# A change to a kernel

A Trainium2 kernel in raw Bass for eight cores. Each change is traced through the code before it is run; then its result is given, and at the end why.

## The inputs

From the reference program:

~~~python
D_MODEL = 1024
BATCH = 8
SEQ = 2048
DEPTH = 1
DEC_BATCH = 128
DEC_SEQ = 1
EXPAND = 2
D_MIX = EXPAND * D_MODEL
W_A = D_MIX // 2
W_B = D_MIX - W_A
CONV_WIDTH = 31
B_HEADS = 8
B_HEAD_DIM = W_B // B_HEADS
CHUNK = 128
D_IN = 3 * W_A + 3 * W_B
EPS = 1e-6
def setup_inputs(seed: int = 0) -> dict:
    key = jax.random.key(seed)
    ks = jax.random.split(key, 16)
    f32 = jnp.float32
    x_prompt = jax.random.normal(ks[0], (BATCH, SEQ, D_MODEL), f32)
    x_sample = jax.random.normal(ks[1], (DEC_BATCH, DEC_SEQ, D_MODEL), f32)
    state_conv = 0.5 * jax.random.normal(ks[2], (DEPTH, DEC_BATCH, CONV_WIDTH - 1, W_A), f32)
    norm_g = 1.0 + 0.01 * jax.random.normal(ks[3], (DEPTH, D_MODEL), f32)
    w_in = jax.random.normal(ks[4], (DEPTH, D_MODEL, D_IN), f32) * D_MODEL ** -0.5
    conv_w = jax.random.normal(ks[5], (DEPTH, CONV_WIDTH, W_A), f32) * CONV_WIDTH ** -0.5
    conv_b = 0.01 * jax.random.normal(ks[6], (DEPTH, W_A), f32)
    a_ln_g = 1.0 + 0.01 * jax.random.normal(ks[7], (DEPTH, W_A), f32)
    a_ln_b = 0.01 * jax.random.normal(ks[8], (DEPTH, W_A), f32)
    b_ln_g = 1.0 + 0.01 * jax.random.normal(ks[9], (DEPTH, W_B), f32)
    b_ln_b = 0.01 * jax.random.normal(ks[10], (DEPTH, W_B), f32)
    w_s = jax.random.normal(ks[11], (DEPTH, B_HEADS, CHUNK, CHUNK), f32) * CHUNK ** -0.5
    b_s = 1.0 + 0.01 * jax.random.normal(ks[12], (DEPTH, B_HEADS, CHUNK), f32)
    w_out = jax.random.normal(ks[13], (DEPTH, D_MIX, D_MODEL), f32) * (0.5 * D_MIX ** -0.5)
    final_g = 1.0 + 0.01 * jax.random.normal(ks[14], (D_MODEL,), f32)
    return {"x_prompt": x_prompt, "x_sample": x_sample, "state_conv": state_conv,
            "norm_g": norm_g, "w_in": w_in, "conv_w": conv_w, "conv_b": conv_b,
            "a_ln_g": a_ln_g, "a_ln_b": a_ln_b, "b_ln_g": b_ln_g, "b_ln_b": b_ln_b,
            "w_s": w_s, "b_s": b_s, "w_out": w_out, "final_g": final_g}
~~~

## The kernel

This version passes the check below. Parts that the changes do not touch are left out, as marked.

~~~python
import numpy as np
from contextlib import ExitStack
import concourse.bass as bass
import concourse.mybir as mybir
from concourse.bass_utils import run_bass_kernel_spmd
F32 = mybir.dt.float32
BF16 = mybir.dt.bfloat16
AF = mybir.ActivationFunctionType
ALU = mybir.AluOpType
AX = mybir.AxisListType
D = 1024
DIN = 6144
CW = 31
EPS = 1e-6
N_CORES = 8
SEQ = 2048
NS = 16
NTOK = SEQ + NS
PH = 16
# ... lines 20 to 22 left out
class Pairs:
    def __init__(self, tiles):
# ... lines 25 to 27 left out
        self.of = {}
    def take(self, eng, key, *release):
        i = self.n % len(self.tiles)
        self.n += 1
        for sem, value in self.held[i]:
            eng.wait_ge(sem, value)
        self.held[i] = [release[j:j + 2] for j in range(0, len(release), 2)]
        self.of[key] = self.tiles[i]
        return self.tiles[i]
V_PE = [0, 1, 2, 3, 4, 5, 6, 7, 8, 9, 16, 10, 15, 11, 12, 13, 14]
V_ORDER = [0, 1, 2, 3, 4, 5, 6, 7, 8, 9, 10, 15, 16, 11, 12, 13, 14]
O_PE = [0, 1, 2, 3, 4, 5, 6, 7, 16, 8, 9, 10, 11, 12, 13, 14, 15]
O_ORDER = [0, 1, 2, 3, 4, 5, 6, 7, 8, 9, 16, 10, 11, 12, 13, 14, 15]
# ... lines 41 to 47 stand in the diff
def bf16_of(tile):
    return tile[:].bitcast(BF16)
def tile_of(n):
    return n * 128, (128 if n < 16 else NS)
def build_program():
# ... lines 53 to 66 left out
    fgB_d = din("fgB", [128, D])
# ... lines 68 to 70 left out
    y_d = dout("y", [SEQ, D])
# ... lines 72 to 77 left out
    with es:
        base = 8320
        place = {"at": base}
        def at(name, off, shape, dt):
            return nc.alloc_sbuf_tensor_at("s_" + name, list(shape), dt, offset=off)
# ... lines 83 to 87 left out
        def new(name, shape, dt=F32):
            n = 4 if dt == F32 else 2
            for s in shape[1:]:
                n *= s
            return at(name, region(n), shape, dt)
        def sem(name):
            return es.enter_context(nc.semaphore(name))
        r_xt = base
        xT = new("xT", [128, 8, NTOK], BF16)
        r2 = region(34816)
        r3 = region(32768)
        mixA = new("mixA", [128, 8, NTOK], BF16)
        r5 = region(33024)
        ring = new("ring", [128, 4, 8, 256], BF16)
        tb = region(12288)
        rl = region(4096)
        Cm = new("Cm", [128, 8, 128])
        wsT = new("wsT", [128, 8, 128], BF16)
        aS = new("aS", [NS, D])
        ident = new("ident", [128, 128], BF16)
        ones = new("ones", [128, 128], BF16)
        vec = new("vec", [128, 56])
        M8 = new("M8", [128, 8])
        mhalf = new("mhalf", [128, 16])
        coef = new("coef", [128, 16])
        sel = new("sel", [128, 4, 16], BF16)
        vnT = new("vnT", [128, 8, NS])
        slS = new("slS", [128, 8, NS], BF16)
        yt = new("yt", [128, 2, 8, 128], BF16)
        smx = new("smx", [128, 51])
# ... lines 118 to 124 stand in the diff
        vhat = at("vhat", r2, [128, 16, D], BF16)
        wst = at("wst", r3, [128, 4, 2048], F32)
        st = at("st", r3, [120, 2, D], F32)
        cw30 = at("cw30", r3 + 8192, [120, D], F32)
        prod = at("prod", r3 + 12288, [120, 4, D], BF16)
        Y = at("Y", r3, [128, 8, PH, 128], BF16)
        WO = at("WO", r3, [128, 16, D], BF16)
        T = at("T", r5, [128, 2, 8, 8, LAGS], BF16)
# ... lines 133 to 139 stand in the diff
        mixB = at("mixB", r5, [128, 8, NTOK], BF16)
        xh = at("xh", tb, [128, 4, D], BF16)
        junk = at("junk", tb + 8192, [128, D], BF16)
# ... lines 143 to 151 left out
        aS4 = at("aS4", r3 + 31744, [128, 256], F32)
        vhatS = at("vhatS", tb + 8192, [NS, D], BF16)
        tS = at("tS", rl, [NS, D], F32)
# ... lines 155 to 160 stand in the diff
        ng, alg, alb, blg, blb, ws00, bs0 = (vec[:, 8 * i:8 * i + 8] for i in range(7))
        xss, xms, xr = smx[:, 0:17], smx[:, 17:34], smx[:, 34:51]
        vbn = smv[:, 0:204].rearrange("p (t k) -> p t k", k=12)
        vmv = smv[:, 204:238].rearrange("p (t k) -> p t k", k=2)
        vr, vnb = smv[:, 238:255], smv[:, 255:272]
        lbn = sml[:, 0:192].rearrange("p (t k) -> p t k", k=12)
# ... lines 167 to 173 stand in the diff
        d_ws = sem("d_ws")
        d_bs = sem("d_bs")
        d_xf = [sem("d_xf%d" % i) for i in range(8)]
# ... lines 177 to 197 left out
        d_yo = [sem("d_yo%d" % i) for i in range(4)]
# ... lines 199 to 208 left out
        pe_yts = sem("pe_yts")
        pe_o = sem("pe_o")
        pe_oh = sem("pe_oh")
        act_ss = sem("act_ss")
        act_xt = sem("act_xt")
        act_sg = sem("act_sg")
# ... lines 215 to 218 left out
        act_gb = sem("act_gb")
        act_nrm = sem("act_nrm")
        act_ln = sem("act_ln")
# ... lines 222 to 227 stand in the diff
        dve_xt = sem("dve_xt")
        dve_wc = sem("dve_wc")
        dve_cm = sem("dve_cm")
# ... lines 231 to 244 left out
        dve_mb = sem("dve_mb")
# ... lines 246 to 251 left out
        dve_slf = sem("dve_slf")
        dve_os = sem("dve_os")
        dve_ya = sem("dve_ya")
# ... lines 255 to 260 stand in the diff
        pool_x = sem("pool_x")
        pool_cs = sem("pool_cs")
# ... lines 263 to 266 left out
        pool_y = sem("pool_y")
        block = es.enter_context(nc.Block())
        @block.tensor
        def _(pe):
            def warm(n, i=3):
                for _ in range(n):
                    pe.matmul(out=pairs.tiles[i][:, 512:1024], lhsT=ones[:], rhs=ones[:, 0:1].broadcast_to([128, 512]),
                              start=True, stop=True)
            def x_transposes(p):
                col, n, t0, nt = PARTS[p]
                if nt == 2:
                    bk = bf16_of(pairs.take(pe, ("xt", p, 0), act_xt, p + 1, dve_xt, p + 1))
                    halves = [bk[:, 0:1024], bk[:, 1024:2048]]
                else:
                    halves = [bf16_of(pairs.take(pe, ("xt", p, 0), act_xt, p + 1)),
                              bf16_of(pairs.take(pe, ("xt", p, 1), dve_xt, p + 1))]
                if p == 0:
                    pe.wait_ge(pool_c, 2)
                for i in range(nt):
                    t = t0 + i
                    pe.wait_ge(dve_xh, t + 1)
                    for k in range(8):
                        c = (k % 4) * n + i * 128
                        ins = pe.transpose(out=halves[k // 4][:, c:c + 128], in_=xh[:, t % 4, k * 128:(k + 1) * 128],
                                           identity=ident[:])
                    ins.then_inc(pe_xt, 1)
            def x_transposes_sample():
                bk = bf16_of(pairs.take(pe, "xts", act_xt, 7))
                pe.wait_ge(dve_xh, 17)
                for k in range(8):
                    ins = pe.transpose(out=bk[:, k * 16:k * 16 + NS], in_=xh[0:NS, 0, k * 128:(k + 1) * 128],
                                       identity=ident[0:NS, 0:NS])
                ins.then_inc(pe_xt, 1)
            def feature_major(bk, s, col, n):
                for j in range(2):
                    for k in range(8):
                        ins = pe.matmul(out=bk[:, j * 512:j * 512 + n], lhsT=ring[:, s, k, j * 128:(j + 1) * 128],
                                        rhs=xT[:, k, col:col + n], start=(k == 0), stop=(k == 7))
                return ins
            def gate(s, p):
                i = G_ORDER.index((s, p))
                bk = pairs.take(pe, ("g", s, p), act_sg, i + 1)
                if p == 0:
                    pe.wait_ge(dve_wc, s + 1)
                if s == 0:
                    pe.wait_ge(act_xt, p + 1)
                    if p < 6:
                        pe.wait_ge(dve_xt, p + 1)
                feature_major(bk, s, PARTS[p][0], PARTS[p][1]).then_inc(pe_g, 1)
            def row_sums():
# ... lines 317 to 319 left out
                for half in range(2):
                    ins = pe.matmul(out=bk[:, half * 512:(half + 1) * 512], lhsT=ones[:],
                                    rhs=wsT[:, 4 * half:4 * half + 4, :].rearrange("p h t -> p (h t)"),
                                    start=True, stop=True)
                ins.then_inc(pe_rs, 1)
            def conv_in(c2, u):
# ... lines 326 to 333 left out
                if u == 8:
                    for k in range(8):
                        w = ring[:, s:s + 2, k, :] if c2 else vW2[:, :, k, :]
                        for j in range(4):
                            ins = pe.matmul(out=bk[32 * j:32 * j + NS, 0:128], lhsT=xT[:, k, SEQ:NTOK],
# ... lines 339 to 341 left out
                for j in range(2):
                    for k in range(8):
                        w = ring[:, s:s + 2, k, :] if c2 else vW2[:, :, k, :]
                        ins = pe.matmul(out=bk[:, j * 512:(j + 1) * 512], lhsT=xT[:, k, 2 * u + j:SEQ:PH], rhs=w,
                                        start=(k == 0), stop=(k == 7))
                ins.then_inc(pe_a, 1)
            def conv(c2, q):
# ... lines 349 to 354 left out
                for g in range(8):
                    for d in range(3):
                        ins = pe.matmul(out=bk[:, g * 128:(g + 1) * 128],
# ... lines 358 to 361 left out
            def v_tile(n):
                t = V_PE[n]
                if t == 16:
                    bk = pairs.take(pe, ("v", t), act_raw, 1)
                    for k in range(8):
                        for j in range(4):
                            w = ring[:, 2 + j, k, :] if j < 2 else vW2[:, j - 2, k, :]
                            ins = pe.matmul(out=bk[32 * j:32 * j + NS, 0:256], lhsT=xT[:, k, SEQ:NTOK], rhs=w,
                                            start=(k == 0), stop=(k == 7))
                    ins.then_inc(pe_v, 1)
# ... lines 372 to 378 left out
                for half in range(2):
                    for k in range(8):
                        w = ring[:, 2:4, k, :] if half == 0 else vW2[:, :, k, :]
                        ins = pe.matmul(out=bk[0:P, half * 512:(half + 1) * 512], lhsT=xT[:, k, col:col + P], rhs=w,
                                        start=(k == 0), stop=(k == 7))
                ins.then_inc(pe_v, 1)
            def v_transposes_sample():
                bk = bf16_of(pairs.take(pe, "vt", dve_vt, 1))
                pe.wait_ge(act_vh, V_ORDER.index(16) + 1)
                for h in range(8):
                    ins = pe.transpose(out=bk[:, h * 16:h * 16 + NS], in_=vhatS[0:NS, h * 128:(h + 1) * 128],
                                       identity=ident[0:NS, 0:NS])
                ins.then_inc(pe_vt, 1)
# ... lines 392 to 398 left out
            def spatial(h, j):
# ... lines 400 to 402 left out
                for i in range(8):
                    ins = pe.matmul(out=bk[:, i * 128:(i + 1) * 128], lhsT=vhat[:, 8 * j + i, h * 128:(h + 1) * 128],
                                    rhs=wsT[:, h, :], start=True, stop=True, skip_group_check=True)
                ins.then_inc(pe_gt, 1)
            def sample_conv():
# ... lines 408 to 410 left out
                for half in range(2):
                    for g in range(4):
                        ins = pe.matmul(out=bk[0:NS, half * 512:(half + 1) * 512], lhsT=sel[0:120, g, :],
                                        rhs=prod[:, g, half * 512:(half + 1) * 512], start=(g == 0), stop=(g == 3))
                ins.then_inc(pe_sc, 1)
            def y_transposes_sample():
                bk = bf16_of(pairs.take(pe, "yts", dve_slf, 1))
                pe.wait_ge(dve_sl, 5)
                for c in range(8):
                    ins = pe.transpose(out=bk[:, c * 16:c * 16 + NS], in_=YS[0:NS, c * 128:(c + 1) * 128],
                                       identity=ident[0:NS, 0:NS])
                ins.then_inc(pe_yts, 1)
            def out_proj(n):
                t = O_PE[n]
                if t == 16:
                    bk = pairs.take(pe, ("o", t), dve_os, 1)
                    for k in range(16):
                        m = mixA if k < 8 else mixB
                        for j in range(4):
                            ins = pe.matmul(out=bk[32 * j:32 * j + NS, 0:256], lhsT=m[:, k % 8, SEQ:NTOK],
                                            rhs=WO[:, k, 256 * j:256 * j + 256], start=(k == 0), stop=(k == 15))
                    ins.then_inc(pe_o, 1)
                    return
                col, P = tile_of(t)
                bk = pairs.take(pe, ("o", t), dve_ya, O_ORDER.index(t) + 1)
# ... lines 436 to 439 left out
                for half in range(2):
                    for k in range(16):
                        if n == 0 and half == 0 and k % 2 == 0:
                            pe.wait_ge(d_wo[k // 2], 16)
                        if half == 0 and k == 8:
                            pe.wait_ge(dve_mb, 36 + t // 4)
# ... lines 446 to 454 stand in the diff
            warm(8)
            gate(0, 0)
            warm(10)
            x_transposes(1)
# ... lines 459 to 480 stand in the diff
            x_transposes(5)
            gate(2, 4)
# ... lines 483 to 503 left out
            for h in range(8):
                for b in range(4):
# ... lines 506 to 520 stand in the diff
                P = tile_of(t)[1]
                act.wait_ge(d_xf[t % 8], 16 * (t // 8 + 1))
                if t:
                    act.wait_ge(act_ss, t)
                act.activation(out=junk[0:P, :], in_=xf[0:P, t % 8, :], func=AF.Square,
                               accum_out=xss[0:P, t:t + 1]).then_inc(act_ss, 1)
            def x_out(p):
                col, n, t0, nt = PARTS[p]
                act.wait_ge(pe_xt, t0 + nt)
                if p == 0:
                    act.wait_ge(d_vec, 16)
                bk = bf16_of(pairs.of["xt", p, 0])
                for k in range(4):
                    ins = act.activation(out=xT[:, k, col:col + n], in_=bk[:, k * n:(k + 1) * n], func=AF.Copy,
                                         scale=ng[:, k:k + 1])
                ins.then_inc(act_xt, 1)
            def x_out_sample():
                act.wait_ge(pe_xt, 17)
                bk = bf16_of(pairs.of["xts"])
                for k in range(8):
                    ins = act.activation(out=xT[:, k, SEQ:NTOK], in_=bk[:, k * 16:k * 16 + NS], func=AF.Copy,
                                         scale=ng[:, k:k + 1])
                ins.then_inc(act_xt, 1)
            def gate(s, p):
                col, n = PARTS[p][0:2]
                act.wait_ge(pe_g, G_ORDER.index((s, p)) + 1)
                act.activation(out=mixA[:, 2 * s:2 * s + 2, col:col + n],
                               in_=pairs.of["g", s, p][:].rearrange("p (a b) -> p a b", a=2)[:, :, 0:n],
                               func=AF.Silu).then_inc(act_sg, 1)
            def tanh(c2, u):
# ... lines 551 to 555 left out
                if u < 8:
                    act.activation(out=th[:, n % 2, :, :], in_=bk[:].rearrange("p (a b) -> p a b", a=2)[:, :, 0:256],
                                   func=AF.Tanh, scale=0.5).then_inc(act_th, 1)
                else:
                    act.activation(out=th[:, n % 2, 0, 0:64], in_=bk[:, 0:64], func=AF.Tanh, scale=0.5).then_inc(act_th, 1)
            def last_rows(j):
                act.wait_ge(d_csp, 32 * (6 + j))
                act.activation(out=rowsf[96:128, :, :].rearrange("q p (g c) -> q g p c", c=8),
                               in_=X[96:128, 1, 16 * j:16 * j + 16, :].rearrange("q g (p c) -> q g p c", c=8),
                               func=AF.Copy, scale=0.5).then_inc(act_cs, 1)
            def v_raw(n):
                act.wait_ge(dve_bn, 2 * n + 2)
                act.activation(out=vraw[:], in_=pairs.of["v", 15][:], func=AF.Copy).then_inc(act_raw, 1)
            def v_raw_sample():
# ... lines 570 to 572 left out
                act.activation(out=vS4[:], in_=pairs.of["v", 16][:, 0:256], func=AF.Copy).then_inc(act_raw, 1)
            def v_norm(n):
                t = V_ORDER[n]
                P = tile_of(t)[1]
# ... lines 577 to 590 left out
                act.activation(out=out, in_=pairs.of["v", t][:] if t < 16 else vrawS[:], func=AF.Identity, scale=vr[0:P, t:t + 1],
                               bias=vnb[0:P, t:t + 1]).then_inc(act_vh, 1)
            def head_gate(h, b):
# ... lines 594 to 600 left out
                act.activation(out=sgb[:, n % 2, 0:cols], in_=pairs.of["b", h, b][:, 0:cols],
                               func=AF.Silu).then_inc(act_gb, 1)
            def conv_norm(f):
                if f == 8:
                    act.wait_ge(dve_ln, 2)
                act.activation(out=Y[:, :, f, :], in_=Y[:, :, f, :], func=AF.Identity, scale=lr[:, f:f + 1],
                               bias=lnb[:, f:f + 1]).then_inc(act_nrm, 1)
            def ln_silu(i):
# ... lines 609 to 614 left out
                act.activation(out=sl[:, i % 2, :].rearrange("p (b f) -> p b f", f=8),
                               in_=turned[i % 2][c].rearrange("p f b -> p b f"), func=AF.Silu, scale=alg[:, c:c + 1],
                               bias=alb[:, c:c + 1]).then_inc(act_ln, 1)
            def ln_silu_sample():
                act.wait_ge(dve_slf, 2)
                act.activation(out=slS[:], in_=slf[:], func=AF.Silu).then_inc(act_lns, 1)
            def y_square_last():
# ... lines 622 to 631 stand in the diff
                if n:
                    act.wait_ge(act_ys, n)
                act.activation(out=yjunk[0:P, :], in_=yb[0:P, n % 4, :], func=AF.Square,
                               accum_out=yss[0:P, n:n + 1]).then_inc(act_ys, 1)
            act.dma_start(out=vec[:], in_=vec_d).then_inc(d_vec, 16)
            act.wait_ge(pool_c, 3)
            act.activation(out=yss[:, 0:1], in_=mhalf[:, 0:1], func=AF.Silu)
            mean_square(0)
            mean_square(1)
            x_out(0)
            mean_square(2)
# ... lines 643 to 675 stand in the diff
            gate(0, 4)
            mean_square(16)
            gate(1, 4)
            x_out(5)
# ... lines 680 to 699 left out
            for h in range(8):
                for b in range(4):
# ... lines 702 to 705 left out
                    if h == 1 and b == 0:
                        conv_norm(14)
                        conv_norm(15)
# ... lines 709 to 715 stand in the diff
                    conv_norm(12)
                    conv_norm(13)
# ... lines 718 to 725 stand in the diff
                P = tile_of(t)[1]
                dve.wait_ge(act_ss, t + 1)
                dve.tensor_scalar(out=xms[0:P, t:t + 1], in0=xss[0:P, t:t + 1], scalar1=1.0 / D, scalar2=EPS,
                                  op0=ALU.mult, op1=ALU.add).then_inc(dve_ms, 1)
            def x_apply(t):
                P = tile_of(t)[1]
# ... lines 732 to 734 left out
                dve.tensor_scalar(out=xh[0:P, t % 4, :], in0=xf[0:P, t % 8, :], scalar1=xr[0:P, t:t + 1], scalar2=None,
                                  op0=ALU.mult).then_inc(dve_xh, 1)
            def weight_cast(s):
                dve.wait_ge(d_wst[s], 16)
                dve.tensor_copy(out=ring[:, s, :, :].rearrange("p k j -> p (k j)"),
                                in_=wst[:, s, :]).then_inc(dve_wc, 1)
            def x_out(p):
                col, n, t0, nt = PARTS[p]
                dve.wait_ge(pe_xt, t0 + nt)
                if p == 0:
                    dve.wait_ge(d_vec, 16)
                bk = bf16_of(pairs.of["xt", p, 0])[:, 1024:2048] if nt == 2 else bf16_of(pairs.of["xt", p, 1])
                for k in range(4):
                    ins = dve.tensor_scalar(out=xT[:, 4 + k, col:col + n], in0=bk[:, k * n:(k + 1) * n],
                                            scalar1=ng[:, 4 + k:5 + k], scalar2=None, op0=ALU.mult)
                ins.then_inc(dve_xt, 1)
            def conv_in(c2, u):
# ... lines 752 to 761 left out
                if u == 8:
                    dve.scalar_tensor_tensor(out=aS4[:, 64 * c2:64 * (c2 + 1)], in0=th[:, n % 2, 0, 0:64], scalar=1.0,
                                             in1=bk[:, 64:128], op0=ALU.add, op1=ALU.mult).then_inc(dve_x, 1)
                    return
                for j in range(2):
                    p = 2 * u + j
                    dve.scalar_tensor_tensor(out=X[:, c2 % 2, :, p * 8:(p + 1) * 8],
                                             in0=th[:, n % 2, j, :].rearrange("p (g c) -> p g c", c=8), scalar=1.0,
                                             in1=bk[:, j * 512 + 256:(j + 1) * 512].rearrange("p (g c) -> p g c", c=8),
                                             op0=ALU.add, op1=ALU.mult).then_inc(dve_x, 1)
            def conv_matrix(i):
# ... lines 773 to 778 left out
                for c in range(8):
                    ins = dve.tensor_scalar(out=T[:, i % 2, :, c, :],
                                            in0=Wl[:, c2 % 2, q * n:(q + 1) * n].rearrange("p (g l) -> p g l", l=LAGS),
                                            scalar1=M8[:, c:c + 1], scalar2=None, op0=ALU.mult)
                ins.then_inc(dve_t, 1)
            def conv_out(i):
# ... lines 785 to 794 left out
                dve.tensor_tensor(out=Y[:, c // 128, :, j:j + 64].rearrange("p f (g c) -> p g f c", c=8),
                                  in0=pairs.of["cv", i][:].rearrange("p (g c f) -> p g f c", f=PH, c=8),
                                  in1=cbB[:, c:c + 64].rearrange("p (g c) -> p g c", c=8).unsqueeze(2)
                                  .broadcast_to([128, 8, PH, 8]), op=ALU.add).then_inc(dve_y, 1)
            def v_stats(n):
                t = V_ORDER[n]
                P = tile_of(t)[1]
# ... lines 802 to 819 left out
            def sample_v():
# ... lines 821 to 827 left out
                dve.tensor_tensor(out=vnT[:], in0=vnT[:], in1=coef[:, 8:16].unsqueeze(2).broadcast_to([128, 8, NS]),
                                  op=ALU.add).then_inc(dve_vt, 1)
            def conv_norm_scale():
# ... lines 831 to 834 left out
                dve.tensor_scalar(out=lmv[:, :, 1], in0=lmv[:, :, 1], scalar1=EPS, scalar2=None,
                                  op0=ALU.add).then_inc(dve_ln, 1)
            def conv_norm_shift():
                dve.wait_ge(pool_l, 1)
                dve.scalar_tensor_tensor(out=lnb[:], in0=lmv[:, :, 0], scalar=-1.0, in1=lr[:], op0=ALU.mult,
                                         op1=ALU.mult).then_inc(dve_ln, 1)
                dve.wait_ge(dve_ln, 2)
            def conv_norm(f):
                dve.tensor_scalar(out=Y[:, :, f, :], in0=Y[:, :, f, :], scalar1=lr[:, f:f + 1], scalar2=lnb[:, f:f + 1],
                                  op0=ALU.mult, op1=ALU.add).then_inc(dve_nrm, 1)
            def head_u(h, b):
                n = h * 5 + b
                dve.wait_ge(act_gb, n + 1)
                if n >= 2:
                    dve.wait_ge(dve_mb, n - 1)
# ... lines 850 to 852 left out
                dve.tensor_tensor(out=ug[:, n % 2, 0:cols], in0=pairs.of["b", h, b][:, 512:512 + cols],
                                  in1=sgb[:, n % 2, 0:cols], op=ALU.mult).then_inc(dve_ug, 1)
            def spatial(h, b):
# ... lines 856 to 860 left out
                if i >= 2:
                    dve.wait_ge(dve_mb, (i - 2) // 4 * 5 + (i - 2) % 4 + 1)
                gk = pairs.of["gt", h, b // 2]
                dve.scalar_tensor_tensor(
# ... lines 865 to 867 left out
                    op0=ALU.mult, op1=ALU.add).then_inc(dve_tm, 1)
            def head_mix(h, b):
                n, i = h * 5 + b, h * 4 + b
                dve.wait_ge(dve_ug, n + 1)
                if b < 4:
                    dve.wait_ge(dve_tm, i + 1)
                    dve.tensor_tensor(out=mixB[:, h, 512 * b:512 * (b + 1)], in0=tm[:, i % 2, :], in1=ug[:, n % 2, :],
                                      op=ALU.mult).then_inc(dve_mb, 1)
                else:
                    if h == 0:
                        dve.wait_ge(dve_vt, 2)
                    dve.tensor_tensor(out=mixB[:, h, SEQ:NTOK], in0=vnT[:, h, :], in1=ug[:, n % 2, 0:NS],
                                      op=ALU.mult).then_inc(dve_mb, 1)
            def sample_products(g):
# ... lines 882 to 884 left out
                dve.tensor_tensor(out=prod[:, g, :], in0=st[:, g % 2, :], in1=cw30[:], op=ALU.mult).then_inc(dve_pr, 1)
            def sample_taps():
# ... lines 887 to 889 left out
                dve.tensor_tensor(out=tS[:], in0=pairs.of["sc"][0:NS, :], in1=cbB[0:NS, :], op=ALU.add).then_inc(dve_sc, 1)
            def sample_last_tap():
                dve.wait_ge(d_w30, 16)
                dve.wait_ge(d_as, 64)
                dve.tensor_tensor(out=w30B[:], in0=w30B[:], in1=aS[:], op=ALU.mult).then_inc(dve_lt, 1)
                dve.wait_ge(dve_lt, 1)
                dve.tensor_tensor(out=w30B[:], in0=w30B[:], in1=tS[:], op=ALU.add).then_inc(dve_lt, 1)
            def sample_norm_scale():
                dve.wait_ge(dve_lt, 2)
                for half in range(2):
                    dve.bn_stats(out=sms[0:NS, 6 * half:6 * half + 6],
                                 in_=w30B[:, half * 512:(half + 1) * 512]).then_inc(dve_sl, 1)
# ... lines 902 to 904 left out
                dve.tensor_scalar(out=sms[0:NS, 13:14], in0=sms[0:NS, 13:14], scalar1=EPS, scalar2=None,
                                  op0=ALU.add).then_inc(dve_sl, 1)
            def sample_norm():
# ... lines 908 to 913 stand in the diff
                    i = 2 * c + half
                    dve.wait_ge(act_ln, i + 1)
                    dve.tensor_tensor(out=m[:, :, 8 * half:8 * half + 8],
                                      in0=sl[:, half, :].rearrange("p (b f) -> p b f", f=8),
                                      in1=m[:, :, 8 * half:8 * half + 8], op=ALU.mult).then_inc(dve_ma, 1)
            def y_add(n):
                P = tile_of(O_ORDER[n])[1]
                t = O_ORDER[n]
                if t < 16:
                    dve.wait_ge(pe_o, O_PE.index(t) + 1)
# ... lines 924 to 926 left out
                dve.tensor_tensor(out=yb[0:P, n % 4, :], in0=pairs.of["o", t][:] if t < 16 else oS[:],
                                  in1=yb[0:P, n % 4, :], op=ALU.add).then_inc(dve_ya, 1)
            def y_sample_out():
                dve.wait_ge(pe_o, O_PE.index(16) + 1)
                dve.tensor_copy(out=oS4[:], in_=pairs.of["o", 16][:, 0:256]).then_inc(dve_os, 1)
            def y_last():
                bk = pairs.of["o", 15]
                dve.wait_ge(pe_oh, 1)
# ... lines 935 to 954 stand in the diff
                dve.tensor_scalar(out=yms[0:P, n:n + 1], in0=yss[0:P, n:n + 1], scalar1=1.0 / D, scalar2=EPS,
                                  op0=ALU.mult, op1=ALU.add).then_inc(dve_ym, 1)
            def y_apply(n):
                P = tile_of(O_ORDER[n])[1]
                dve.wait_ge(pool_y, n + 1)
                if n == 0:
                    dve.wait_ge(d_fg, 16)
                dve.scalar_tensor_tensor(out=yb[0:P, n % 4, :], in0=yb[0:P, n % 4, :], scalar=yr[0:P, n:n + 1],
                                         in1=fgB[0:P, :], op0=ALU.mult, op1=ALU.mult).then_inc(dve_yf, 1)
            for t in range(2):
                x_scale(t)
                x_apply(t)
            weight_cast(0)
            x_out(0)
            for t in (2, 3):
                x_scale(t)
# ... lines 971 to 982 stand in the diff
            x_out(3)
            dve.wait_ge(pool_c, 2)
            dve.tensor_reduce(out=M8[:], in_=ident[:].rearrange("p (j c) -> p c j", c=8), axis=AX.X,
                              op=ALU.add).then_inc(dve_c, 1)
            dve.wait_ge(dve_c, 1)
            dve.tensor_scalar(out=M8[:], in0=M8[:], scalar1=0.5, scalar2=None, op0=ALU.mult).then_inc(dve_c, 1)
            dve.tensor_tensor(out=coef[:, 0:8], in0=ws00, in1=blg, op=ALU.mult).then_inc(dve_c, 1)
            dve.tensor_tensor(out=coef[:, 8:16], in0=ws00, in1=blb, op=ALU.mult).then_inc(dve_c, 1)
# ... lines 991 to 998 stand in the diff
            x_apply(16)
            for g in range(4):
# ... lines 1001 to 1005 left out
            for h in range(8):
                dve.scalar_tensor_tensor(out=Cm[:, h, :], in0=pairs.of["rs"][:, h * 128:(h + 1) * 128],
                                         scalar=blb[:, h:h + 1], in1=Cm[:, h, :], op0=ALU.mult,
                                         op1=ALU.add).then_inc(dve_cm, 1)
# ... lines 1010 to 1021 left out
            dve.tensor_scalar(out=aS4[:], in0=aS4[:], scalar1=0.5, scalar2=None, op0=ALU.mult).then_inc(dve_as, 1)
# ... lines 1023 to 1033 left out
            for h in range(8):
                for b in range(4):
# ... lines 1036 to 1053 left out
                        conv_norm(7)
                        sample_last_tap()
                    if h == 2 and b == 1:
# ... lines 1057 to 1075 stand in the diff
            for n in range(16):
                if O_ORDER[n] == 8:
                    y_sample_out()
# ... lines 1079 to 1083 left out
        def _(pool):
# ... lines 1085 to 1097 left out
            def last_rows(c2, j):
# ... lines 1099 to 1106 left out
                pool.tensor_scalar(out=rowsf[96:128, :, :].rearrange("q p (g c) -> q g p c", c=8),
                                   in0=X[96:128, c2 % 2, 16 * j:16 * j + 16, :].rearrange("q g (p c) -> q g p c", c=8),
                                   scalar1=0.5, scalar2=None, op0=ALU.mult).then_inc(pool_cs, 1)
# ... lines 1110 to 1128 left out
            for t in range(17):
                P = tile_of(t)[1]
# ... lines 1131 to 1141 left out
            pool.wait_ge(pe_g, G_ORDER.index((1, 6)) + 1)
            load_slot(6, 0)
            load_slot(7, 1)
            pool.wait_ge(pe_g, G_ORDER.index((3, 6)) + 1)
# ... lines 1146 to 1164 left out
            for n in range(17):
                t = V_ORDER[n]
                P = tile_of(t)[1]
# ... lines 1168 to 1191 left out
            for n in range(17):
                P = tile_of(O_ORDER[n])[1]
# ... lines 1194 to 1196 left out
        def _(sp):
            def load_x(t):
                P = tile_of(t)[1]
# ... lines 1200 to 1203 left out
            def load_gate(s):
                sp.dma_start(out=wst[:, s, :], in_=win_d[s]).then_inc(d_wst[s], 16)
# ... lines 1206 to 1237 left out
            def load_y(n):
                t = O_ORDER[n]
                col, P = tile_of(t)
                if n >= 4:
                    sp.wait_ge(d_yo[n % 4], 16 * (n // 4))
                sp.dma_start(out=yb[0:P, n % 4, :], in_=x_d[col:col + P, :] if t < 16 else xs_d).then_inc(d_yb[n % 4], 16)
            def store_y(n):
                t = O_ORDER[n]
                col, P = tile_of(t)
                sp.wait_ge(dve_yf, n + 1)
                sp.dma_start(out=y_d[col:col + P, :] if t < 16 else ys_d, in_=yb[0:P, n % 4, :]).then_inc(d_yo[n % 4], 16)
            load_x(0)
            load_x(1)
            load_gate(0)
# ... lines 1252 to 1260 stand in the diff
            for t in range(8, 17):
                load_x(t)
            sp.dma_start(out=wsf[:].rearrange("p h t -> p (h t)"), in_=wsT_d).then_inc(d_ws, 16)
# ... lines 1264 to 1301 left out
            sp.dma_start(out=fgB[:], in_=fgB_d).then_inc(d_fg, 16)
            for n in range(16):
# ... lines 1304 to 1306 left out
                        sp.dma_start(out=oS[:, 256 * j:256 * j + 256], in_=oS4[32 * j:32 * j + NS, :]).then_inc(d_os, 16)
                store_y(n)
# ... lines 1309 to 1315 stand in the diff
            sp.wait_ge(d_css, 16)
            sp.wait_ge(d_shift, 16)
# ... lines 1318 to 1320 left out
def _host_layout(inp):
# ... lines 1322 to 1324 left out
    def rows(v, n):
        return np.ascontiguousarray(np.broadcast_to(np.asarray(v, f).reshape(1, 1024), (n, 1024)))
# ... lines 1327 to 1342 left out
    vec = np.concatenate([pc(inp[k][0]) for k in ("norm_g", "a_ln_g", "a_ln_b", "b_ln_g", "b_ln_b")]
                         + [np.broadcast_to(ws[:, 0, 0].reshape(1, 8), (128, 8)),
                            np.broadcast_to(bs[:, 0].reshape(1, 8), (128, 8))], 1)
# ... lines 1346 to 1384 left out
~~~

## The check

Each version is built for the chip and then run in the instruction-level simulator with its race detector on. The run must end, and the outputs must be finite and agree with the reference within bounds. A version can fail by a data race, a semaphore race, a deadlock, NaN or inf, wrong values, a read of memory that it has not written, or a refusal by the build. The simulator fills memory that was never written with NaN and refuses most reads of bytes that still belong to an earlier tile.

## Change 1, to the kernel above

~~~diff
--- before.py
+++ after.py
@@ -41,7 +41,7 @@
 CHUNKS = {(1, 3): 0, (2, 2): 1, (3, 0): 2, (3, 3): 3, (4, 2): 4, (5, 0): 5, (5, 3): 6, (6, 2): 7}
 PARTS = [(0, 256, 0, 2), (256, 256, 2, 2), (512, 256, 4, 2), (768, 256, 6, 2), (1024, 512, 8, 4), (1536, 512, 12, 4),
          (SEQ, NS, 16, 1)]
-G_ORDER = [(0, 0), (1, 0), (0, 1), (1, 1), (2, 0), (2, 1), (3, 0), (3, 1), (0, 2), (1, 2), (2, 2), (3, 2), (0, 3), (1, 3),
+G_ORDER = [(0, 0), (1, 0), (0, 1), (1, 1), (2, 0), (0, 2), (1, 2), (2, 1), (2, 2), (3, 0), (3, 1), (3, 2), (0, 3), (1, 3),
            (2, 3), (3, 3), (0, 4), (1, 4), (2, 4), (3, 4), (0, 5), (1, 5), (0, 6), (1, 6), (2, 5), (3, 5), (2, 6), (3, 6)]
 def x_count(c2, u):
     return c2 * 17 + min(2 * u + 2, 17)
@@ -118,7 +118,7 @@
         smv = new("smv", [128, 17 * 12 + 17 * 2 + 34])
         sml = new("sml", [128, 16 * 12 + 16 * 2 + 32])
         sms = new("sms", [128, 16])
-        smy = new("smy", [128, 53])
+        smy = new("smy", [128, 54])
         xf = at("xf", r2, [128, 8, D], F32)
         X = at("X", r2, [128, 2, NG, 128], BF16)
         XT = at("XT", r2 + 16384, [128, 2, NG, NBK + 16], BF16)
@@ -133,7 +133,7 @@
         Wl = at("Wl", r5 + 12288, [128, 2, NG * LAGS], BF16)
         vW2 = at("vW2", r5 + 18432, [128, 2, 8, 256], BF16)
         cbB = at("cbB", r5 + 26720, [128, D], F32)
-        slf = at("slf", r5 + 24768, [128, 8, NS], F32)
+        slf = at("slf", r5 + 28896, [128, 8, NS], F32)
         yt2 = at("yt2", r5 + 28896, [128, 2, 8, 128], BF16)
         w30B = at("w30B", r5 + 22624, [NS, D], F32)
         YS = at("YS", r5 + 26720, [NS, D], BF16)
@@ -155,6 +155,7 @@
         sl = at("sl", rl, [128, 2, D], BF16)
         yb = at("yb", r_xt, [128, 4, D], F32)
         fgB = at("fgB", r_xt + 16384, [128, D], F32)
+        ylz = at("ylz", r_xt + 27648, [128, D], F32)
         yjunk = at("yjunk", r_xt + 20480, [128, D], BF16)
         oS4 = at("oS4", r_xt + 22528, [128, 256], F32)
         oS = at("oS", r_xt + 23552, [NS, D], F32)
@@ -167,7 +168,7 @@
         lmv = sml[:, 192:224].rearrange("p (t k) -> p t k", k=2)
         lr, lnb = sml[:, 224:240], sml[:, 240:256]
         yss, yms, yr = smy[:, 0:17], smy[:, 17:34], smy[:, 34:51]
-        ylast, yhalf = smy[:, 51:52], smy[:, 52:53]
+        ylast, yhalf = smy[:, 51:53], smy[:, 53:54]
         turned = [[yt[:, j], yt2[:, j]] + [Y[:, c, 8 * j:8 * j + 8, :] for c in range(6)] for j in range(2)]
         pairs = Pairs([es.enter_context(nc.psum_tensor("pp%d" % i, [128, 1024], F32)) for i in range(4)])
         d_vec = sem("d_vec")
@@ -222,6 +223,7 @@
         act_lns = sem("act_lns")
         act_ys = sem("act_ys")
         act_yh = sem("act_yh")
+        act_yf = sem("act_yf")
         dve_c = sem("dve_c")
         dve_ms = sem("dve_ms")
         dve_xh = sem("dve_xh")
@@ -255,6 +257,7 @@
         dve_yh = sem("dve_yh")
         dve_ym = sem("dve_ym")
         dve_yf = sem("dve_yf")
+        dve_yz = sem("dve_yz")
         pool_c = sem("pool_c")
         pool_ws = sem("pool_ws")
         pool_z = sem("pool_z")
@@ -446,9 +449,16 @@
                         m = mixA if k < 8 else mixB
                         ins = pe.matmul(out=bk[0:P, half * 512:(half + 1) * 512], lhsT=m[:, k % 8, col:col + P],
                                         rhs=WO[:, k, half * 512:(half + 1) * 512], start=(k == 0), stop=(k == 15))
-                    if n == 16 and half == 0:
-                        ins.then_inc(pe_oh, 1)
                 ins.then_inc(pe_o, 1)
+            def out_proj_last():
+                bk = pairs.take(pe, ("o", 15), dve_ya, 17)
+                pe.wait_ge(dve_mb, 39)
+                for c, n in ((0, 512), (512, 256), (768, 256)):
+                    for k in range(16):
+                        m = mixA if k < 8 else mixB
+                        ins = pe.matmul(out=bk[:, c:c + n], lhsT=m[:, k % 8, 1920:2048], rhs=WO[:, k, c:c + n],
+                                        start=(k == 0), stop=(k == 15))
+                    ins.then_inc(pe_oh if c < 768 else pe_o, 1)
             pe.wait_ge(pool_c, 3)
             warm(28)
             x_transposes(0)
@@ -459,22 +469,22 @@
             gate(1, 0)
             gate(0, 1)
             gate(1, 1)
+            x_transposes(2)
+            pe.wait_ge(act_sg, 2)
+            warm(3)
             gate(2, 0)
-            gate(2, 1)
-            pe.wait_ge(act_sg, 5)
-            warm(4, 2)
-            x_transposes(2)
-            warm(3, 2)
-            gate(3, 0)
-            gate(3, 1)
             gate(0, 2)
             gate(1, 2)
+            gate(2, 1)
+            gate(2, 2)
+            gate(3, 0)
             x_transposes(3)
-            gate(2, 2)
+            gate(3, 1)
             gate(3, 2)
-            for s in range(3):
-                gate(s, 3)
+            gate(0, 3)
+            gate(1, 3)
             x_transposes(4)
+            gate(2, 3)
             gate(3, 3)
             gate(0, 4)
             gate(1, 4)
@@ -506,15 +516,16 @@
                     if b % 2 == 0 and h:
                         spatial(h, b // 2)
                     head_in(h, b)
+                    if b == 0 and h == 5:
+                        y_transposes_sample()
                     if b == 0 and h == 0:
                         spatial(0, 0)
                     if b == 2 and h == 0:
                         spatial(0, 1)
                 head_in(h, 4)
-                if h == 4:
-                    y_transposes_sample()
-            for n in range(17):
+            for n in range(16):
                 out_proj(n)
+            out_proj_last()
         @block.scalar
         def _(act):
             def mean_square(t):
@@ -622,10 +633,17 @@
                 act.wait_ge(dve_yh, 1)
                 act.wait_ge(act_ys, 16)
                 act.activation(out=yjunk[:, 0:512], in_=yb[:, 0, 0:512], func=AF.Square,
-                               accum_out=ylast[:]).then_inc(act_yh, 1)
+                               accum_out=ylast[:, 0:1]).then_inc(act_yh, 1)
+                act.wait_ge(dve_yh, 3)
+                act.activation(out=yjunk[:, 512:768], in_=yb[:, 0, 512:768], func=AF.Square,
+                               accum_out=ylast[:, 1:2]).then_inc(act_yh, 1)
                 act.wait_ge(dve_ya, 17)
-                act.activation(out=yjunk[:, 512:1024], in_=yb[:, 0, 512:1024], func=AF.Square,
+                act.activation(out=yjunk[:, 768:1024], in_=yb[:, 0, 768:1024], func=AF.Square,
                                accum_out=yss[:, 16:17]).then_inc(act_ys, 1)
+            def y_apply_last():
+                act.wait_ge(dve_yz, 1)
+                act.wait_ge(pool_y, 17)
+                act.activation(out=ylz[:, 512:1024], in_=ylz[:, 512:1024], func=AF.Copy, scale=yr[:, 16:17]).then_inc(act_yf, 1)
             def y_square(n):
                 P = tile_of(O_ORDER[n])[1]
                 act.wait_ge(dve_ya, n + 1)
@@ -643,33 +661,33 @@
             mean_square(3)
             gate(0, 0)
             x_out(1)
+            mean_square(4)
+            mean_square(5)
             gate(1, 0)
             gate(0, 1)
-            mean_square(4)
             gate(1, 1)
-            mean_square(5)
+            x_out(2)
             gate(2, 0)
+            gate(0, 2)
+            mean_square(6)
+            gate(1, 2)
+            mean_square(7)
             gate(2, 1)
-            x_out(2)
-            mean_square(6)
+            mean_square(8)
+            gate(2, 2)
+            mean_square(9)
             gate(3, 0)
-            mean_square(7)
+            mean_square(10)
+            x_out(3)
             gate(3, 1)
-            gate(0, 2)
-            mean_square(8)
-            gate(1, 2)
-            x_out(3)
-            mean_square(9)
-            gate(2, 2)
-            mean_square(10)
+            mean_square(11)
             gate(3, 2)
-            mean_square(11)
+            mean_square(12)
             gate(0, 3)
-            mean_square(12)
+            mean_square(13)
             gate(1, 3)
-            mean_square(13)
+            x_out(4)
             gate(2, 3)
-            x_out(4)
             mean_square(14)
             gate(3, 3)
             mean_square(15)
@@ -709,7 +727,7 @@
                     if (h, b) in CHUNKS:
                         ln_silu(2 * CHUNKS[h, b])
                         ln_silu(2 * CHUNKS[h, b] + 1)
-                    if h == 5 and b == 2:
+                    if h == 6 and b == 0:
                         ln_silu_sample()
                 head_gate(h, 4)
                 if h == 0:
@@ -718,8 +736,9 @@
             for n in range(16):
                 y_square(n)
             y_square_last()
-            act.wait_ge(dve_yf, 18)
-            act.dma_start(out=y_d[1920:2048, 512:1024], in_=yb[:, 0, 512:1024]).then_inc(d_yo[0], 16)
+            y_apply_last()
+            act.wait_ge(act_yf, 1)
+            act.dma_start(out=y_d[1920:2048, 512:1024], in_=ylz[:, 512:1024]).then_inc(d_yo[0], 16)
         @block.vector
         def _(dve):
             def x_scale(t):
@@ -908,6 +927,14 @@
                 dve.wait_ge(pool_s, 1)
                 dve.tensor_scalar(out=YS[:], in0=w30B[:], scalar1=sms[0:NS, 12:13], scalar2=sms[0:NS, 14:15],
                                   op0=ALU.subtract, op1=ALU.mult).then_inc(dve_sl, 1)
+            def sample_affine():
+                dve.wait_ge(pe_yts, 1)
+                bk = bf16_of(pairs.of["yts"])
+                dve.tensor_tensor(out=slf[:], in0=bk[:, 0:128].rearrange("p (c s) -> p c s", s=NS),
+                                  in1=alg.unsqueeze(2).broadcast_to([128, 8, NS]), op=ALU.mult).then_inc(dve_slf, 1)
+                dve.wait_ge(dve_slf, 1)
+                dve.tensor_tensor(out=slf[:], in0=slf[:], in1=alb.unsqueeze(2).broadcast_to([128, 8, NS]),
+                                  op=ALU.add).then_inc(dve_slf, 1)
             def mix_a(c):
                 m = mixA[:, c, 0:SEQ].rearrange("p (b f) -> p b f", f=PH)
                 for half in range(2):
@@ -935,20 +962,33 @@
                 dve.wait_ge(d_yb[0], 80)
                 dve.tensor_tensor(out=yb[:, 0, 0:512], in0=bk[:, 0:512], in1=yb[:, 0, 0:512],
                                   op=ALU.add).then_inc(dve_yh, 1)
+                dve.wait_ge(dve_yh, 1)
+                dve.tensor_tensor(out=ylz[:, 0:512], in0=yb[:, 0, 0:512], in1=fgB[:, 0:512], op=ALU.mult)
                 dve.wait_ge(act_yh, 1)
-                dve.tensor_scalar(out=yhalf[:], in0=ylast[:], scalar1=1.0 / D, scalar2=EPS, op0=ALU.mult,
+                dve.tensor_scalar(out=yhalf, in0=ylast[:, 0:1], scalar1=1.0 / D, scalar2=EPS, op0=ALU.mult,
                                   op1=ALU.add).then_inc(dve_yh, 1)
+                dve.wait_ge(pe_oh, 2)
+                dve.tensor_tensor(out=yb[:, 0, 512:768], in0=bk[:, 512:768], in1=yb[:, 0, 512:768],
+                                  op=ALU.add).then_inc(dve_yh, 1)
+                dve.wait_ge(dve_yh, 3)
+                dve.tensor_tensor(out=ylz[:, 512:768], in0=yb[:, 0, 512:768], in1=fgB[:, 512:768], op=ALU.mult)
                 dve.wait_ge(pe_o, 17)
-                dve.tensor_tensor(out=yb[:, 0, 512:1024], in0=bk[:, 512:1024], in1=yb[:, 0, 512:1024],
+                dve.tensor_tensor(out=yb[:, 0, 768:1024], in0=bk[:, 768:1024], in1=yb[:, 0, 768:1024],
                                   op=ALU.add).then_inc(dve_ya, 1)
+                dve.wait_ge(act_yh, 2)
+                dve.scalar_tensor_tensor(out=yhalf, in0=ylast[:, 1:2], scalar=1.0 / D, in1=yhalf, op0=ALU.mult,
+                                         op1=ALU.add).then_inc(dve_yh, 1)
+                dve.wait_ge(dve_ya, 17)
+                dve.tensor_tensor(out=ylz[:, 768:1024], in0=yb[:, 0, 768:1024], in1=fgB[:, 768:1024],
+                                  op=ALU.mult).then_inc(dve_yz, 1)
                 dve.wait_ge(act_ys, 17)
-                dve.wait_ge(dve_yh, 2)
-                dve.scalar_tensor_tensor(out=yms[:, 16:17], in0=yss[:, 16:17], scalar=1.0 / D, in1=yhalf[:], op0=ALU.mult,
+                dve.wait_ge(dve_yh, 4)
+                dve.scalar_tensor_tensor(out=yms[:, 16:17], in0=yss[:, 16:17], scalar=1.0 / D, in1=yhalf, op0=ALU.mult,
                                          op1=ALU.add).then_inc(dve_ym, 1)
                 dve.wait_ge(pool_y, 17)
-                for c in (0, 512):
-                    dve.scalar_tensor_tensor(out=yb[:, 0, c:c + 512], in0=yb[:, 0, c:c + 512], scalar=yr[:, 16:17],
-                                             in1=fgB[:, c:c + 512], op0=ALU.mult, op1=ALU.mult).then_inc(dve_yf, 1)
+                dve.wait_ge(dve_yz, 1)
+                dve.tensor_scalar(out=ylz[:, 0:512], in0=ylz[:, 0:512], scalar1=yr[:, 16:17], scalar2=None,
+                                  op0=ALU.mult).then_inc(dve_yf, 1)
             def y_scale(n):
                 P = tile_of(O_ORDER[n])[1]
                 dve.wait_ge(act_ys, n + 1)
@@ -971,12 +1011,12 @@
                 x_apply(t)
             weight_cast(1)
             x_out(1)
-            weight_cast(2)
             for t in (4, 5):
                 x_scale(t)
                 x_apply(t)
+            weight_cast(2)
+            x_out(2)
             weight_cast(3)
-            x_out(2)
             for t in (6, 7):
                 x_scale(t)
                 x_apply(t)
@@ -991,8 +1031,11 @@
             dve.wait_ge(dve_c, 4)
             dve.tensor_tensor(out=coef[:, 8:16], in0=coef[:, 8:16], in1=bs0, op=ALU.add).then_inc(dve_c, 1)
             for p in (4, 5):
-                for t in range(4 * p - 8, 4 * p - 4):
-                    x_scale(t)
+                t0 = 4 * p - 8
+                x_scale(t0)
+                for t in range(t0, t0 + 4):
+                    if t < t0 + 3:
+                        x_scale(t + 1)
                     x_apply(t)
                 x_out(p)
             x_scale(16)
@@ -1057,19 +1100,13 @@
                         sample_norm_scale()
                     if h == 3 and b == 1:
                         sample_norm()
+                    if h == 5 and b == 1:
+                        sample_affine()
                     if (h, b) in CHUNKS:
                         mix_a(CHUNKS[h, b])
                 head_u(h, 4)
                 head_mix(h, 4)
-                if h == 4:
-                    dve.wait_ge(pe_yts, 1)
-                    bk = bf16_of(pairs.of["yts"])
-                    dve.tensor_tensor(out=slf[:], in0=bk[:, 0:128].rearrange("p (c s) -> p c s", s=NS),
-                                      in1=alg.unsqueeze(2).broadcast_to([128, 8, NS]), op=ALU.mult).then_inc(dve_slf, 1)
-                    dve.wait_ge(dve_slf, 1)
-                    dve.tensor_tensor(out=slf[:], in0=slf[:], in1=alb.unsqueeze(2).broadcast_to([128, 8, NS]),
-                                      op=ALU.add).then_inc(dve_slf, 1)
-                if h == 5:
+                if h == 6:
                     dve.wait_ge(act_lns, 1)
                     dve.tensor_tensor(out=mixA[:, :, SEQ:NTOK], in0=slS[:], in1=mixA[:, :, SEQ:NTOK],
                                       op=ALU.mult).then_inc(dve_mas, 1)
@@ -1252,9 +1289,9 @@
             load_x(2)
             load_x(3)
             load_gate(1)
-            load_gate(2)
             load_x(4)
             load_x(5)
+            load_gate(2)
             load_gate(3)
             load_x(6)
             load_x(7)
@@ -1309,7 +1346,7 @@
                 if n + 3 < 17:
                     load_y(n + 3)
             sp.wait_ge(dve_yf, 17)
-            sp.dma_start(out=y_d[1920:2048, 0:512], in_=yb[:, 0, 0:512]).then_inc(d_yo[0], 16)
+            sp.dma_start(out=y_d[1920:2048, 0:512], in_=ylz[:, 0:512]).then_inc(d_yo[0], 16)
             for i in range(4):
                 sp.wait_ge(d_yo[i], 96 if i == 0 else 64)
             sp.wait_ge(d_csp, 256)
~~~

### Trace

1. The diff, in order.
 - `G_ORDER`: (0,2), (1,2) move earlier. This sets the `act_sg`/`pe_g` values.
 - `smy` 53 to 54 columns; `ylast` is two columns, `yhalf` column 53.
 - `slf` moves from r5+24768 to r5+28896; new `ylz` at r_xt+27648.
 - New semaphores `act_yf`, `dve_yz`.
 - `out_proj` loses its `pe_oh`; `out_proj_last` computes columns 0:512, 512:768, 768:1024.
 - PE and ACT gate order; a `warm(3)` on pair 3.
 - `y_transposes_sample` moves to (5,0), `sample_affine` to DVE (5,1), `ln_silu_sample` to ACT (6,0), the `dve_mas` product to the end of h=6.
 - Tail on ACT and DVE: `ylast` pieces, `ylz`, `y_apply_last`.
 - DVE start-up order and the p=4,5 loop; SP moves `load_gate(2)` after `load_x(5)`; the final stores read `ylz`.

2. Does the PE order equal `G_ORDER`? PE: 00, 10, 01, 11, 20, 02, 12, 21, 22, 30, 31, 32, 03, 13, 23, 33, 04, 14. ACT: 00, 10, 01, 11, 20, 02, 12, 21, 22, 30, 31, 32, 03, 13, 23, 33, 04, 14. The list agrees entry by entry, so each `act_sg` value means its own gate.

3. Pair slots by hand: xt0 in 0, g00 in 1, xt1 in 2, g10 in 3, g01 in 0, g11 in 1, xt2 in 2. Does `warm(3)`, writing `pairs.tiles[3][:, 512:1024]`, hit g10 while ACT still reads it? `pe.wait_ge(act_sg, 2)` stands before it, and g10 is index 1, so value 2 is its release. Then g20 takes 3, g02 0, g12 1, g21 2 (after `act_xt` 3 and `dve_xt` 3), g22 3, g30 0, xt3 1, g31 2, g32 3, g03 0, g13 1, xt4 2 and 3. Each take waits on its holder's own release. The number of takes is unchanged, so later slots keep their phase.

4. Start-up cycles. `gate(2,0)` needs `dve_wc` 3. DVE does x_apply(4), x_apply(5), then `weight_cast(2)`; its x_scale(5) needs `act_ss` 6, and ACT runs `mean_square(5)` before `gate(1,0)`. `x_out(2)` on both engines needs `pe_xt` 6, which PE issues after g11. `gate(0,2)` then has `act_xt` 3 and `dve_xt` 3. x_scale(6) needs `mean_square(6)`, after ACT's g02: no cycle. g30 needs `dve_wc` 4, cast before x_scale(6). SP loads `wst` slot 2 before slot 3, with no wait shown in `load_gate`.

5. The p loop: for p=4 it gives scale 8, 9, apply 8, scale 10, apply 9, scale 11, apply 10, apply 11. The scales stay in order of t, so `dve_ms` keeps its meaning. The deepest case is x_scale(15) before x_apply(14): ACT's `mean_square(15)` follows g33, which PE reaches after xt4 (tiles 8 to 11 only). x_scale(16) follows x_out(5), and `mean_square(16)` follows g04, before xt5. No cycle appears. The bodies of `load_x` and the wait lines of `x_apply` are left out.

6. `slf`: 8*16*4 = 512 bytes at r5+28896. `mixB` rows are 2064*2 = 4128 bytes, and 7*4128 = 28896, so `slf` lies in head 7's row. It also lies in `yt2` (28896 to 32992) and `cbB` (26720 to 30816). Is `yt2` still read? It is `turned[j][1]`, chunk 1, at (2,2); `mix_a(1)` waits for `act_ln` 4 on DVE before DVE reaches (5,1). `cbB` is read by DVE's own `conv_out` and `sample_taps`, and DVE has waited `dve_y` 16 and `dve_sc` 1 before it reaches (5,1). Can head 7 overwrite `slf` before ACT has read it? DVE waits `act_lns` 1 at the end of h=6. Closed by that wait.

7. `YS` spans 26720 to 28768, in head 6's row (24768 to 28896). PE reads it at (5,0), and DVE waits `pe_yts` 1 at (5,1), before h=6. Pair takes around it: spatial(5,0), head_in(5,0), yts, head_in(5,1), spatial(5,1). spatial(5,1) reuses spatial(5,0)'s slot, whose last reader is DVE at (5,0), ahead of `head_u(5, 0)`, so DVE can get there. `dve_slf` 1 releases yts four takes later. ACT (6,0) waits `dve_slf` 2, produced at DVE (5,1). No deadlock.

8. `ylz`: oS ends at 23552+4096 = 27648; `ylz` ends at 31744, and `xT` is 33024 bytes. The old `xT` bytes were read by PE before the output projection, and DVE first writes `ylz` after `pe_oh` 1. `smy` grows by four bytes.

9. Tail counts. `dve_yh`: first add 1, `yhalf` 2, second add 3, combine 4. ACT waits 1, then 3; `act_yh` gives 1 and 2. DVE waits `act_yh` 2 before the combine, and 4 before `yms`. `dve_ya` 17, `act_ys` 17, `dve_ym` 17, `pool_y` 17 follow in a line. The sum is y1/D + EPS + y2/D + y3/D, as needed. The `ylz` products without an increment precede the one that raises `dve_yz`; the Trainium skill states strict FIFO for this queue. `dve_yf` reaches 16+1 = 17, and `d_yo[0]` 64+32 = 96.

10. PSUM in `out_proj_last`. A pair is `[128, 1024]` F32, 4096 bytes per partition: two banks, columns 0:512 and 512:1024, with four pairs filling all eight. The old code cut at 512, one bank per half. Now 512:768 and 768:1024 share the second bank. After the second piece `ins.then_inc(pe_oh...)` brings `pe_oh` to 2, and PE goes straight on to sixteen matmuls into `bk[:, 768:1024]`.

11. Does DVE read that bank meanwhile? DVE does `dve.wait_ge(pe_oh, 2)` and then `dve.tensor_tensor(out=yb[:, 0, 512:768], in0=bk[:, 512:768], ...)`. Its next PE wait, `pe_o` 17, comes only after that read. PE has no wait between pieces two and three. So nothing orders the read against third-piece writes in the same bank and the same four quadrants. The Trainium skill's PSUM page says two engines in one bank and quadrant collide even at disjoint columns, with an error and no arbitration. The columns being disjoint does not close it.

12. Is overlap actual? DVE reaches the wait after a 512-column add, a product and a small scale that waits on ACT's square, while PE runs sixteen 256-column matmuls for piece two. It then reads 256 columns while PE runs sixteen more. Overlap is expected. Elsewhere the printed split readers use one bank each: `x_out` takes columns 0:1024 and 1024:2048 of the BF16 view, and the heads use 0:512 on ACT and 512 upward on DVE. In `conv_in` ACT and DVE share a bank, but DVE's operand `th` comes from the ACT read.

13. `start=True` of piece three clears only bits of the finished piece two, so its values stay. Stores read finished `ylz`: `act_yf` 1 and `dve_yf` 17 cover both halves.

14. Weighing: the gate order, slots, `slf` move and tail counts hold. The one fault is the DVE read of `bk[:, 512:768]` against PE writes of `bk[:, 768:1024]` in one bank, unordered. Data values would be right if the bank rule were not enforced, which leaves some chance of a pass. The forecast is a data race in the form of a PSUM bank conflict.

Verdict before the run: it fails with a data race (chance of passing: 29 in 100).

### Result

The version failed with a data race.

~~~text
PsumBankConflict: PSUM bank conflict (core 0): DVE READ(pp2) and the earlier PE WRITE(pp2) both use PSUM bank 5, partitions 0-31, and nothing orders them: the earlier instruction is PE instruction #3331 and engine DVE is only synchronized with PE instructions through #3315.
Prior Instruction I-3741 :  PE Matmult out=[dt.float32@pp2_set+768:[[1024, 128], [1, 256]]] in=[dt.bfloat16@s_WO_73_set+16128:[[16384, 128], [1, 256]], dt.bfloat16@s_mixB_82_set+16368:[[16512, 128], [1, 128]]] start_tensor_calc=False stop_tensor_calc=True tile_size=(128, 128) tile_position=(0, 0)  update:S[pe_o]++1
Current Instruction I-5445 : DVE TensorTensor out=[dt.float32@s_yb_98_set+512:[[4096, 128], [1, 256]]] in=[dt.float32@pp2_set+512:[[1024, 128], [1, 256]], dt.float32@s_yb_98_set+512:[[4096, 128], [1, 256]]] op=AluOpType.add  update:S[dve_yh]++1
~~~

## Trying a fix

Steps 10 and 11 found it: I-3741 writes `pp2` from column 768, I-5445 reads from 512, both in bank 5. `pe_oh` 2 covers PE only through #3315, not #3331. Piece three needs another bank; `pp3` is next, which spares PE a stall on DVE's read.

~~~diff
--- before.py
+++ after.py
@@ -455,4 +455,6 @@
                 pe.wait_ge(dve_mb, 39)
                 for c, n in ((0, 512), (512, 256), (768, 256)):
+                    if c == 768:
+                        bk = pairs.take(pe, "oz", dve_ya, 17)
                     for k in range(16):
                         m = mixA if k < 8 else mixB
@@ -974,5 +976,5 @@
                 dve.tensor_tensor(out=ylz[:, 512:768], in0=yb[:, 0, 512:768], in1=fgB[:, 512:768], op=ALU.mult)
                 dve.wait_ge(pe_o, 17)
-                dve.tensor_tensor(out=yb[:, 0, 768:1024], in0=bk[:, 768:1024], in1=yb[:, 0, 768:1024],
+                dve.tensor_tensor(out=yb[:, 0, 768:1024], in0=pairs.of["oz"][:, 768:1024], in1=yb[:, 0, 768:1024],
                                   op=ALU.add).then_inc(dve_ya, 1)
                 dve.wait_ge(act_yh, 2)
~~~

Piece three now goes to the second bank of `pp3`, which piece two's reader never touches. Its take waits for `dve_ya` 14, the release of output tile 12, which DVE reaches before `y_last`, so no cycle arises. No later take shifts phase, `pe_o` still ends at 17, and no PSUM is added. A second fault hidden in the `ylz` or `ylast` tail is the remaining risk; its counts check out by hand. Chance of passing: 88 in 100.

The patched version passed the check.

The pass confirms that the bank conflict is gone and that no second fault stood behind it in the simulator; the patched version was not run on a chip. The patch cures the fault: piece three goes to columns 768:1024 of `pp3`, half of that pair's second bank, so DVE's early read and the three-piece split both stay. The new order is PE's wait for `dve_ya` 14 before piece three, which the reuse of `pp3` needs. The printed lines show no other place to mend.

## Why change 1 failed

The deciding rule, from the message and the Trainium skill's PSUM page, is that two engines may not touch one bank and quadrant unordered, even at disjoint columns. Before the change the cut at 512 protected these lines: `pe_oh` freed one bank while PE filled the other, and the second half was read after `pe_o` 17. By that page a chip raises an error and colliding reads mostly return wrong data, so an overlap would harm a run; this kernel was not run on a chip.

The trace in hindsight. The forecast was right. Step 11 decided it, with step 10 placing both accesses in the pair's second bank. Step 12's overlap in time was an estimate; the message needs only the missing order. Step 5 rests partly on left-out lines of `load_x` and `x_apply`, as it says; step 7 counts pair takes from PE's printed loop, but the take lines of `head_in` and `spatial` and part of DVE's loop are left out. The patched version keeps the gate order, the `slf` move and the tail counts, and its pass settles those doubts for the simulator.

To carry over. When a PSUM result is cut into more pieces so that another engine can start early, check each early read against TensorE's later writes: either they go to another bank or other quadrants, or a wait orders them after the read. Disjoint columns of one bank and quadrant still conflict.
